# A change to a kernel

A Trainium2 kernel in Tile. Each change is traced through the code before it is run; then its result is given, and at the end why.

## The inputs

From the reference program:

~~~python
D_MODEL = 1024
BATCH = 1
SEQ = 256
DEPTH = 2
F32 = jnp.float32
CTX_LEN = 256
GRID_W = 64
N_EVEN = (DEPTH + 1) // 2
N_ODD = DEPTH // 2
N_MOD = 6
NORM_EPS = 1e-6
ML_HEADS = 4
ML_DH = 128
ML_W = ML_HEADS * ML_DH
ML_CHUNK = 64
AT_HEADS = 8
AT_KV = 2
AT_G = AT_HEADS // AT_KV
AT_DH = 64
AT_W = AT_HEADS * AT_DH
AT_KVW = AT_KV * AT_DH
Q_BLOCK = 128
ROPE_THETA = 10000.0
ROPE_NF = AT_DH // 4
EV_SPLITS = (ML_W, 2 * ML_W, 3 * ML_W, 4 * ML_W, 4 * ML_W + 4 * ML_HEADS,
             4 * ML_W + 4 * ML_HEADS + AT_W, 4 * ML_W + 4 * ML_HEADS + AT_W + AT_KVW)
EV_IN = 4 * ML_W + 4 * ML_HEADS + AT_W + 2 * AT_KVW
EV_MIX = ML_W + AT_W
S5_W = 512
S5_GSIZE = 16
S5_GROUPS = S5_W // S5_GSIZE
S5_N = 64
S5_CHUNK = 128
SSD_HEADS = 8
SSD_P = 64
SSD_W = SSD_HEADS * SSD_P
SSD_G = 2
SSD_N = 128
SSD_CONV = 3
SSD_CHUNK = 128
SSD_CONV_CH = SSD_W + 2 * SSD_G * SSD_N
OD_SPLITS = (S5_W, S5_W + SSD_W, S5_W + SSD_W + SSD_CONV_CH)
OD_MIX = S5_W + SSD_W
MOE_GROUPS = 4
~~~

The reference program's inputs, by name, type and shape:

~~~text
x: float32 [1, 256, 1024]
c: float32 [1, 1024]
ctx: float32 [1, 256, 1024]
c_ctx: float32 [1024]
ada_w: float32 [2, 1024, 6144]
ada_b: float32 [2, 6144]
norm_mix: float32 [2, 1024]
norm_ffn: float32 [2, 1024]
ev_w_in: float32 [1, 1024, 2832]
ev_w_out: float32 [1, 1024, 1024]
ml_gate_b: float32 [1, 16]
ml_norm: float32 [1, 512]
at_q_norm: float32 [1, 64]
at_k_norm: float32 [1, 64]
od_w_in: float32 [1, 1024, 2064]
od_w_out: float32 [1, 1024, 1024]
s5_a_re: float32 [1, 2, 32, 64]
s5_a_im: float32 [1, 2, 32, 64]
s5_log_dt: float32 [1, 2, 32]
s5_b_re: float32 [1, 2, 32, 64, 16]
s5_b_im: float32 [1, 2, 32, 64, 16]
s5_c_re: float32 [1, 2, 32, 16, 64]
s5_c_im: float32 [1, 2, 32, 16, 64]
s5_d: float32 [1, 512]
s5_glu_w: float32 [1, 512, 512]
s5_glu_b: float32 [1, 512]
ssd_conv_w: float32 [1, 3, 1024]
ssd_conv_b: float32 [1, 1024]
ssd_dt_bias: float32 [1, 2, 8]
ssd_a_log: float32 [1, 2, 8]
ssd_d: float32 [1, 8]
ssd_norm: float32 [1, 512]
moe_gr_w: float32 [2, 1024, 4]
moe_gr_b: float32 [2, 4]
moe_er_w: float32 [2, 1024, 16]
moe_er_b: float32 [2, 16]
moe_w_gate: float32 [2, 16, 1024, 512]
moe_w_up: float32 [2, 16, 1024, 512]
moe_w_down: float32 [2, 16, 512, 1024]
~~~

## The kernel

This version passes the check below. Parts that the changes do not touch are left out, as marked.

~~~python
import math
from itertools import chain, cycle
from contextlib import ExitStack, contextmanager
import concourse.bass as bass
import concourse.tile as tile
from concourse import mybir
from concourse._compat import with_exitstack
from concourse.bass import ds
F32 = mybir.dt.float32
F32R = mybir.dt.float32r
BF = mybir.dt.bfloat16
I32 = mybir.dt.int32
# ... lines 13 to 17 left out
DRAM = bass.MemoryType.DRAM
D = 1024
KD = 8
T = 512
NT = 4
EPS = 1e-6
NEG = -1.0e30
class Net:
    def __init__(self, ctx, tc, a):
        self.tc, self.nc, self.a = tc, tc.nc, a
        self.n, self.shsc, self.md, self.mcol, self.bgw, self.pools = 0, {}, {}, {}, iter(()), []
        ctx.enter_context(tc.manual_schedule(engines={mybir.EngineType.SP}))
        self.const = ctx.enter_context(tc.tile_pool(name="const", bufs=1))
        self.dr = ctx.enter_context(tc.tile_pool(name="dr", bufs=1, space=DRAM))
    @contextmanager
    def sub(self, name, **sb):
        with self.tc.tile_pool(name=name, bufs=1, reuse_waits="tile") as p:
            self.pools.append((p, sb))
            yield
            self.pools.pop()
    @contextmanager
    def phase(self, name, ps, **sb):
        with self.tc.tile_pool(name=name + "s", bufs=2, reuse_waits="tile") as self.sm, self.sub(name, **sb), \
                self.tc.tile_pool(name=name + "p", bufs=1, space=PSUM, reuse_waits="tile") as self.pp:
            self.npb = ps
            yield
    def nm(self, s):
        self.n += 1
        return f"{s}_{self.n}"
    def t(self, tag, shape, dt=F32):
        p, sb = next(x for x in reversed(self.pools) if tag in x[1])
        if isinstance(sb[tag], str):
            return self.t(sb[tag], shape, dt)
        if not isinstance(sb[tag], int):
            return self.t(next(sb[tag]), shape, dt)
        return p.tile(list(shape), dt, name=self.nm(tag), tag=tag, bufs=sb[tag])
    def ps(self, shape=(128, 512), tag="ps", dt=F32):
        if isinstance(self.npb[tag], str):
            tag = self.npb[tag]
        return self.pp.tile(list(shape), dt, name=self.nm("ps"), tag=tag, bufs=self.npb[tag])
    def split(self, hi, lo, src, eng=None):
        self.nc.scalar.copy(hi, src)
        (eng or self.nc.vector).tensor_sub(lo, src, hi.bitcast(F32))
# ... lines 61 to 69 left out
        nc.vector.tensor_scalar(i0, v.bitcast(I32), 1, None, op0=ALU.logical_shift_right)
# ... lines 71 to 80 left out
    def setup(self):
# ... lines 82 to 89 left out
        self.ident = c.tile([128, 128], F32, name="ident")
        nc.vector.tensor_scalar(self.ident, jp, 0.0, None, op0=ALU.is_equal)
# ... lines 92 to 98 left out
    def x(self, i):
        return self.xs[i // 2][:, i % 2, :]
# ... lines 101 to 117 left out
    def ada_a(self, l):
# ... lines 119 to 135 left out
        sh = self.const.tile([128, 2, KD], F32, name=self.nm("sh"), tag="shc", bufs=2)
# ... lines 137 to 145 left out
    def ada_b(self, l):
        nc = self.nc
        self.mcol[l] = self.const.tile([128, 2, 2, KD], F32, name=self.nm("mcol"), tag="mcol", bufs=2)
        md = self.md[l] = self.dr.tile([2, 4096], F32, name=self.nm("mod"))
# ... lines 150 to 172 left out
        for _ in range(n):
# ... lines 174 to 176 left out
    def after(self, ins, *deps):
        for d in deps:
            self.tc.add_manual_dep(ins.ins, d.ins.name, mybir.DependencyInfo(mybir.DependencyClass.NoSync, mybir.DependencyReason.DATA),
                                   reason="slots")
# ... lines 181 to 207 left out
                p = self.ps(tag=("ps", "a", "b")[kp % 3])
# ... lines 209 to 224 left out
    def h1T(self, out, xT, sh, sc, chunked=False):
# ... lines 226 to 245 left out
class Even(Net):
    def even_consts(self):
# ... lines 248 to 252 left out
        self.m0, self.m1 = mk[:, 0:512], mk[:, 384:896]
# ... lines 254 to 264 left out
        for j in range(2):
            g = self.ag[:, j, :]
            gs = g.rearrange("p (r s f) -> p r s f", r=2, s=2)[:, :, ::-1, :]
# ... lines 268 to 271 left out
    def in_w(self, src, c0, c1, eng=None, lo="wl"):
        src, n = src.rearrange("(p k) f -> p k f", k=KD), c1 - c0
        return self.split_w([(lambda w, k=k: [(w, src[:, k:k + 4, c0:c1])]) for k in (0, 4)], n, ("wh", lo), eng)
    def split_w(self, loads, n, tags, eng=None, hold=()):
# ... lines 276 to 290 left out
    def attn_prep(self, ax, i, qT, kT, va):
# ... lines 292 to 303 left out
        for j, (c0, nh) in enumerate(((16, 8), (528, 2))):
            src = ax[:, c0:c0 + 64 * nh]
            dst = self.t("s2", [128, 512])[:, :64 * nh]
# ... lines 307 to 309 left out
            else:
                t = self.t("s2", [128, 512])[:, :64 * nh]
                s4 = src.rearrange("p (h r s f) -> p h r s f", r=2, s=2, f=16)
# ... lines 313 to 407 left out
    def mlstm(self, cols, nM, qT, kT, v1, hh):
# ... lines 409 to 411 left out
        for h in range(ML_H):
            W = []
# ... lines 414 to 435 left out
            for sb in range(4):
# ... lines 437 to 439 left out
                for d in range(2):
                    w, offs, _ = W[d]
# ... lines 442 to 444 left out
            for tb in range(4):
                pn = self.ps([128, 2, 129], "b")
                for d in range(2):
                    w, _, where = W[d]
# ... lines 449 to 474 left out
    def even(self, hT, bg):
# ... lines 476 to 482 left out
        for j, (c0, c1) in enumerate(((0, 262), (262, 524), (524, 784))):
            w = self.in_w(src, 2048 + c0, 2048 + c1)
            for i in range(NT):
                p = self.ps([128, c1 - c0])
                self.nat(p, hT, w, i)
                if (i + j) % 2:
                    nc.scalar.copy(ax[i][:, c0:c1], p)
                else:
                    nc.vector.tensor_copy(ax[i][:, c0:c1], p)
            self.bg(next(bg))
        for i in range(NT):
# ... lines 494 to 497 left out
        mixA = [self.t("mA", [128, 4, T], F32R) for _ in range(2)]
        self.attn(qTa, kTa, va, mixA)
        cols, nM = self.ml_gates(gp)
        qT = self.t("m8", [128, ML_H, T])
        kT = self.t("m8", [128, ML_H, T])
        for j, dst in enumerate((qT, kT)):
            for hp in range(2):
                w = self.in_w(src, 512 * j + 256 * hp, 512 * j + 256 * hp + 256)
                for h in range(2 * hp, 2 * hp + 2):
                    p = self.ps()
                    self.tra(p, hT, w, (h % 2) * 128)
                    if j:
                        nc.vector.tensor_scalar(dst[:, h, :], p, 128 ** -0.5, None, op0=ALU.mult)
                    else:
                        nc.scalar.copy(dst[:, h, :], p)
                self.bg(next(bg))
        v1 = self.t("m8", [128, NT, ML_H, 130])
        nc.gpsimd.memset(v1[:, :, :, 128:130], 1.0)
        for c in range(2):
            w = self.in_w(src, 1024 + 256 * c, 1280 + 256 * c)
            for i in range(NT):
                p = self.ps([128, 256])
# ... lines 520 to 525 stand in the diff
            w = self.in_w(src, 1536 + 256 * c, 1792 + 256 * c)
            for i in range(NT):
                p = self.ps([128, 256])
                self.nat(p, hT, w, i)
                og, h = self.t("og", [128, 256]), hh[:, i, 2 * c:2 * c + 2, :].rearrange("p h d -> p (h d)")
                nc.scalar.activation(og, p, AF.Sigmoid)
                nc.gpsimd.tensor_mul(og, og, mlg[:, 256 * c:256 * c + 256])
                nc.gpsimd.tensor_mul(h, h, og)
            self.bg(next(bg))
        mixM = [self.t("hT", [128, 4, T], F32R) for _ in range(2)]
# ... lines 536 to 538 left out
    def out_proj0(self, mix):
        wo = self.a["ev_w_out"][0]
        for ins in self.load_x():
            self.after(ins, self.lastW, self.lastP)
        ws = []
        for c, tags in enumerate((("wh", "wl"), ("wh", "wl"), ("hT", "hT"), ("m8", "m8"))):
            f = slice(256 * c, 256 * c + 256)
# ... lines 546 to 548 left out
            ws.append(self.split_w(loads, 256, tags, hold=(self.lastW, self.lastP)))
        def mm(p, i, c4):
            for k in range(KD):
                o = self.mm3(p, self.hk(mix, k, slice(i * 128, i * 128 + 128)), [z[:, k, :] for z in ws[c4]], k == 0, k == KD - 1)
            return o
        self.out_proj(mm, 0, range(NT), (self.lastP,))
    def out_proj(self, mm, l, tiles, hold):
        nc, g = self.nc, {}
        conds = sorted({0 if i < 2 else 1 for i in tiles})
        for r in conds:
            g[r] = self.bcast(self.md[l], r, 0, *hold)
        self.moe_prep(l, len(tiles), conds, hold)
        late, n = None, len(tiles)
# ... lines 562 to 566 left out
                p = self.ps([128, 256], ("ps", "a")[c4 % 2])
# ... lines 568 to 577 left out
    def layer0(self):
        with self.phase("E", dict(ps=2, a=2, b=2, o=1, d=1), wh=2, wl=2), self.sub("Eh", hT=4), \
# ... lines 580 to 588 left out
            xT = [self.t("m8", [128, 4, T]) for _ in range(2)]
# ... lines 590 to 609 left out
NE = 16
class Moe(Even):
    def moe_consts(self):
# ... lines 613 to 617 left out
        self.slot = c.tile([128, 96], F32, name="slot")
        nc.gpsimd.iota(self.slot, pattern=[[1, 96]], base=1, channel_multiplier=0, allow_small_or_imprecise_dtypes=True)
# ... lines 620 to 625 left out
    def first_max(self, v, nt):
# ... lines 627 to 634 left out
        oh = self.sm.tile([128, nt, 4], F32, name=self.nm("foh"), tag="foh", bufs=3)
        nc.vector.tensor_tensor(oh, k, km[:, :, None].to_broadcast([128, nt, 4]), op=ALU.is_equal)
        return oh, m
    def moe_prep(self, l, nt, conds, hold):
        nc = self.nc
        if l == 0:
            self.h2d = self.dr.tile([nt * 128, D], F32, name=self.nm("h2d"))
        else:
            self.hN = self.const.tile([128, nt, D], F32, name=self.nm("x"), tag="x", bufs=2)
# ... lines 644 to 663 left out
        self.lg = self.const.tile([128, nt, 20], F32, name=self.nm("lg"), tag="lg", bufs=1)
    def moe_norm(self, l, j, i, chunk, ss, last):
# ... lines 666 to 672 left out
        xT = self.t("s2", [128, 2, 128])
# ... lines 674 to 676 left out
        for k in range(2):
            kk = 2 * chunk + k
# ... lines 679 to 703 left out
    def route(self, lg, nt):
        nc, sm = self.nc, self.sm
# ... lines 706 to 710 left out
        gs = sm.tile([128, 2, nt], F32, name=self.nm("gs"), tag="gs")
# ... lines 712 to 720 left out
        w = self.const.tile([128, 2, nt], F32, name=self.nm("wj"), tag="wj", bufs=1)
# ... lines 722 to 727 left out
        self.OH = OH = []
        for oh in (oh1, oh2):
            o = sm.tile([128, nt, 16], F32, name=self.nm("OH"), tag="OH")
            nc.vector.tensor_mul(o.rearrange("p n (g i) -> p n g i", g=4), bc(ohg[:, :, :, None], 128, nt, 4, 4),
                                 bc(oh[:, :, None, :], 128, nt, 4, 4))
            OH.append(o)
        sel = sm.tile([128, nt, 16], BF, name=self.nm("sel"), tag="sel")
        nc.vector.tensor_add(sel, OH[0], OH[1])
        pr_ = self.ps([128, nt + 1, 16], "tr")
# ... lines 737 to 741 left out
        self.R1 = sm.tile([128, nt, 16], F32, name=self.nm("R1"), tag="R1", bufs=1)
        nc.vector.scalar_tensor_tensor(self.R1, pr_[:, 0:nt, :], 1.0, sel, op0=ALU.add, op1=ALU.mult)
        cm = sm.tile([128, 2], F32, name=self.nm("cm"), tag="cm")
        nc.vector.tensor_reduce(cm[:, 0:1], pr_[:, nt, :], axis=AX.X, op=ALU.max)
        ci = sm.tile([128, 1], I32, name=self.nm("ci"), tag="ci", bufs=1)
        nc.vector.tensor_copy(ci, cm[:, 0:1])
        return w, ci
    def ranks(self, nt, V=True):
        nc, sm = self.nc, self.sm
        self.V, self.rank = [], []
        for j in range(2):
            t = sm.tile([128, nt, 16], F32, name=self.nm("rt"), tag="rtmp")
            nc.vector.tensor_mul(t, self.OH[j], self.R1)
            rk = sm.tile([128, nt], F32, name=self.nm("rk"), tag="rk")
            nc.vector.tensor_reduce(rk, t, axis=AX.X, op=ALU.add)
            self.rank.append(rk)
            if V:
                v = sm.tile([128, nt, 32], BF, name=self.nm("V"), tag="V")
                nc.vector.tensor_scalar(v[:, :, 0:16], self.OH[j], self.pcol[:, j:j + 1], None, op0=ALU.mult)
                nc.vector.tensor_mul(v[:, :, 16:32], self.OH[j], self.irow[:, 0:nt, :])
                self.V.append(v)
    def slots(self, nt, C, rnd, tag=""):
        nc, sm = self.nc, self.sm
# ... lines 765 to 771 stand in the diff
        nc.vector.tensor_scalar(f[:, 0, :], p[:, 16:32], 256.0, -1.0, op0=ALU.mult, op1=ALU.add)
        nc.vector.tensor_add(f[:, 1, :], f[:, 0, :], p[:, 0:16])
        nc.vector.tensor_scalar(f[:, 2, :], f[:, 1, :], 0.0, None, op0=ALU.max)
        gi = sm.tile([C, 2, 16], I32, name=self.nm("gi"), tag="gi" + tag, bufs=1)
        nc.vector.tensor_copy(gi[:, 0, :], f[:, 2, :])
        nc.vector.tensor_scalar(gi[:, 1, :], gi[:, 0, :], 1, None, op0=ALU.logical_shift_right)
        nc.vector.tensor_scalar(f[:, 3, :], f[:, 1, :], 0.0, 65536.0, op0=ALU.is_lt, op1=ALU.mult)
        nc.vector.tensor_add(f[:, 3, :], f[:, 3, :], f[:, 1, :])
        si = sm.tile([128, 2, 16], I32, name=self.nm("si"), tag="si" + tag, bufs=1)
        for b, (n, s) in enumerate(((2, 64), (4, 32))[:1 + (C > 64)]):
            for c in range(n):
                nc.vector.tensor_scalar(si[c * s:(c + 1) * s, b, :], f[64 * b:64 * b + s, 3, :], float(n), float(c), op0=ALU.mult, op1=ALU.add)
        return gi[:, 1, :], si
    def expert_w(self, l, e, eng=None):
        nc, a = self.nc, self.a
        eng = eng or (nc.sync,)
        self.lastD = d = []
        gu = [[self.t("w", [128, 4, 512]) for _ in range(2)] for _ in range(2)]
        wd = [self.t("w", [128, 2, D]) for _ in range(2)]
        for h in range(2):
            for t, nm in zip(gu, ("moe_w_gate", "moe_w_up")):
                d.append(eng[0].dma_start(t[h], a[nm][l, ds(e, 1)].rearrange("o (p h k) f -> p (o h) k f", h=2, k=4)[:, h]))
        for h in range(2):
            eng[-1].dma_start(wd[h], a["moe_w_down"][l, ds(e, 1)].rearrange("o (h p k) f -> (o h) p k f", h=2, k=2)[h])
        return (lambda k: gu[0][k // 4][:, k % 4, :], lambda k: gu[1][k // 4][:, k % 4, :], lambda h, k: wd[h][:, k, :])
    def gather(self, gi, C):
        nc = self.nc
        xg = self.t("xg", [C, D])
        self.lastG = nc.gpsimd.indirect_dma_start(out=xg, out_offset=None, in_=self.h2d[:, :],
                                                  in_offset=bass.IndirectOffsetOnAxis(ap=gi, axis=0))
        xv = xg.rearrange("q (d b) -> q b d", b=KD)
        xT = self.t("xT", [128, KD, C])
        for q in range(2):
            p = self.ps([128, 4, C], "x")
            for k in range(4):
                nc.tensor.transpose(p[:, k, :], xv[:, 4 * q + k, :], self.ident[:C, :C])
            if q:
                nc.scalar.copy(xT[:, 4:8, :], p)
            else:
                nc.vector.tensor_copy(xT[:, 0:4, :], p)
        return xT
    def expert_up(self, xT, ws, C):
        nc = self.nc
        wg, wu, _ = ws
        P = self.ps(tag="gu")
        Q = self.ps([128, 256], "gu") if C > 64 else None
        for k in range(KD):
            for j in range(4):
                self.up = nc.tensor.matmul(P[32 * j:32 * j + 32, :], xT[:, k, 32 * (j % 2):32 * (j % 2) + 32], (wg, wu)[j // 2](k),
                                           start=(k == 0), stop=(k == KD - 1))
            for j in range(4 if C > 64 else 0):
                nc.tensor.matmul(Q[32 * j:32 * j + 32, :], xT[:, k, 64:96], (wg, wu)[j // 2](k)[:, (j % 2) * 256:(j % 2) * 256 + 256],
                                 start=(k == 0), stop=(k == KD - 1))
        act = []
        for p, n in ((P, 512), (Q, 256))[:1 + (C > 64)]:
            s = self.t("s2", [64, 512])[:, :n]
            nc.scalar.activation(s, p[0:64, :], AF.Silu)
            nc.vector.tensor_mul(s, s, p[64:128, :])
            act.append(s)
        return act
    def expert_down(self, act, ws, si, C):
        nc, wd = self.nc, ws[2]
        tr = self.ps([128, 384], "tr")
        n1 = 384 if C > 64 else 256
        for n in range(4):
            h, kk = divmod(n, 2)
            nc.tensor.transpose(tr[:, n * 64:n * 64 + 64], act[0][:, h * 256 + kk:(h + 1) * 256:2], self.ident[0:64, 0:64])
        for kk in range(2 if C > 64 else 0):
            nc.tensor.transpose(tr[:, 256 + kk * 64:320 + kk * 64], act[1][:, kk::2], self.ident[0:64, 0:64])
        aT = self.t("aT", [128, 384])
        self.lastA = nc.vector.tensor_copy(aT[:, :n1], tr[:, :n1])
        O = self.ps(tag="o")
        O2 = self.ps([128, 256], "o") if C > 64 else None
        for n in range(4):
            h, kk = divmod(n, 2)
            for j in range(4):
                hf, b = divmod(j, 2)
                nc.tensor.matmul(O[32 * j:32 * j + 32, :], aT[:, n * 64 + 32 * b:n * 64 + 32 * b + 32], wd(h, kk)[:, hf * 512:hf * 512 + 512],
                                 start=(n == 0), stop=(n == 3))
            o = 256 + kk * 64 + 32 * h
            for c in range(4 if C > 64 else 0):
                nc.tensor.matmul(O2[32 * c:32 * c + 32, :], aT[:, o:o + 32], wd(h, kk)[:, c * 256:c * 256 + 256],
                                 start=(n == 0), stop=(n == 3))
        y = self.t("y2", [128, 512])
        nc.scalar.copy(y, O)
        self.scatter(y, si[0], 512)
        if C > 64:
            y = self.t("y1", [128, 256])
            nc.vector.tensor_copy(y, O2)
            self.scatter(y, si[1], 256)
    def scatter(self, y, idx, n):
        rows = self.yd.rearrange("t (c f) -> (t c) f", f=n)
        st = self.nc.gpsimd.indirect_dma_start(out=rows, out_offset=bass.IndirectOffsetOnAxis(ap=idx, axis=0), in_=y, in_offset=None,
                                               bounds_check=rows.shape[0] - 1, oob_is_err=False)
# ... lines 866 to 961 stand in the diff
        p = self.ps([128, 2, 16], "o")
        for j in range(2):
            for i in range(nt):
                o = sm.tile([128, 2, 64], F32, name=self.nm("oh"), tag="ohc")
                nc.vector.tensor_scalar(o, self.slot[:, None, 0:64].to_broadcast([128, 2, 64]), self.rank[j][:, i:i + 1], None, op0=ALU.is_equal)
                v = sm.tile([128, 2, 16], F32, name=self.nm("vc"), tag="vc")
                nc.vector.tensor_scalar(v[:, 0, :], self.OH[j][:, i, :], self.tok1[:, i:i + 1], None, op0=ALU.mult)
                nc.vector.tensor_scalar(v[:, 1, :], self.OH[j][:, i, :], w[:, j, i:i + 1], None, op0=ALU.mult)
# ... lines 970 to 973 left out
    def pick(self, e0, nt):
        nc = self.nc
        S = []
        for j in range(nt):
            o = self.t("S", [128, 4, 64], F32R)
            nc.vector.tensor_tensor(o, self.slot[:, None, 0:64].to_broadcast([128, 4, 64]),
                                    self.R1[:, j, e0:e0 + 4, None].to_broadcast([128, 4, 64]), op=ALU.is_equal)
            S.append(o.rearrange("p e s -> p (e s)"))
        xT = self.t("xT", [128, KD, 256])
        for kp in range(KD // 2):
            p = self.ps([128, 2, 256], "x" if e0 else "acc")
            for kk in range(2):
                for j in range(nt):
                    for z in range(2):
                        nc.tensor.matmul(p[:, kk, :], self.hs[z][:, j, :].rearrange("q (d b) -> q b d", b=KD)[:, 2 * kp + kk, :], S[j],
                                         start=(j == 0 and z == 0), stop=(j == nt - 1 and z == 1))
            o = xT[:, 2 * kp:2 * kp + 2, :]
            if kp % 2:
                nc.scalar.copy(o, p)
            else:
                nc.vector.tensor_copy(o, p)
        return [xT[:, :, 64 * i:64 * i + 64] for i in range(4)]
    def expert_tr(self, act):
        nc = self.nc
        tr = self.ps([128, 256], "o")
        for n in range(4):
            h, kk = divmod(n, 2)
            self.after(nc.tensor.transpose(tr[:, n * 64:n * 64 + 64], act[0][:, h * 256 + kk:(h + 1) * 256:2], self.ident[0:64, 0:64]), self.up)
        aT = self.t("aT", [128, 256])
        nc.vector.tensor_copy(aT, tr)
        return aT
    def expert_out(self, aT, ws, e, sc):
        nc, wd = self.nc, ws[2]
        dst = self.t("D", [128, 256], F32R)
        nc.vector.tensor_scalar(dst, self.trow, sc[:, 0, e:e + 1], None, op0=ALU.is_equal)
        O = self.ps(tag="o")
        for n in range(4):
            h, kk = divmod(n, 2)
            for j in range(4):
                hf, b = divmod(j, 2)
# ... lines 1014 to 1016 left out
        nc.scalar.activation(y[0], O, AF.Copy, scale=sc[:, 1, e:e + 1])
        nc.vector.scalar_tensor_tensor(y[1], O, sc[:, 1, e:e + 1], y[0].bitcast(F32), op0=ALU.mult, op1=ALU.subtract)
        return y, dst
    def expert_sum(self, r, acc, first, last):
        y, dst = r
        for j in range(len(acc)):
            for z in range(2):
                for hf in range(2):
                    h = slice(64 * hf, 64 * hf + 64)
                    self.nc.tensor.matmul(acc[j][hf], dst[h, j * 128:(j + 1) * 128], y[z][h, :], start=(first and z == 0), stop=(last and z == 1))
    def moe1(self, out):
        nc, nt, C = self.nc, 2, 64
        with self.phase("M1", dict(gu=2, x=1, o=1, acc=4, tr="o"), wb=2), self.sub("M1h", hs=2), self.sub("M1e", we=2), \
                self.sub("M1d", xT=2, S=2, s2=3, aT=2, yh=2, yl=2, D=2, tr=1, y2="yh", xg="w", cy="w"), self.sub("M1a", wa=8), \
                self.sub("M1c", wc=4, w=cycle(["wc"] * 4 + ["wa"] * 8 + ["wb"] * 2 + ["we"] * 2)):
            with self.tc.high_priority(offset=2000):
                ws = {0: self.expert_w(1, 0, (nc.gpsimd, nc.sync))}
            self.trow = self.t("tr", [128, 256])
# ... lines 1035 to 1037 left out
            self.hs = [self.t("hs", [128, nt, D], F32R) for _ in range(2)]
            for j in range(nt):
                for f in (slice(0, 512), slice(512, 1024)):
                    nc.scalar.copy(self.hs[0][:, j, f], self.hN[:, j, f])
                    nc.gpsimd.tensor_sub(self.hs[1][:, j, f], self.hN[:, j, f], self.hs[0][:, j, f].bitcast(F32))
            self.wj, ci = self.route(self.lg, nt)
            xT = self.pick(0, nt)
            sc = self.slot_cols(nt, self.wj)
            acc = [[self.ps(tag="acc") for _ in range(2)] for _ in range(nt)]
            act, res = None, []
            for e in range(NE + 2):
                if e < NE:
                    if e % 4 == 2 and e + 2 < NE:
                        xT += self.pick(e + 2, nt)
# ... lines 1052 to 1058 stand in the diff
                    act = self.expert_up(xT[e], ws[e], C)
                if 0 < e <= NE:
                    aT = self.expert_tr(prev)
                if e > 1:
                    self.expert_sum(res.pop(0), acc, e == 2, e == NE + 1)
                if 0 < e <= NE:
# ... lines 1065 to 1071 stand in the diff
                    t = self.t("s2", [128, 512])
                    nc.vector.tensor_mul(t, acc[j][hf], g[:, f])
                    x = self.x(2 + j)[:, f]
                    (nc.gpsimd if hf else nc.vector).tensor_add(x, x, t)
                nc.sync.dma_start(out[j * 128:(j + 1) * 128, :], self.x(2 + j))
SH = 8
# ... lines 1078 to 1083 stand in the diff
    def exp_acc(self, out, x):
        nc, sh = self.nc, list(x.shape)
        t = [self.sm_t(sh, f"ea{i}") for i in range(3)]
        ki = self.sm_t(sh, "eai", I32)
        nc.vector.tensor_scalar(t[0], x, -87.0, 87.0, op0=ALU.max, op1=ALU.min)
        nc.vector.tensor_scalar(t[1], t[0], 1.0 / math.log(2.0), 12582912.0, op0=ALU.mult, op1=ALU.add)
        nc.vector.tensor_scalar(t[1], t[1], 12582912.0, None, op0=ALU.subtract)
# ... lines 1091 to 1100 left out
    def log1p(self, out, e):
        nc, sh = self.nc, list(e.shape)
        z, z2, p = (self.sm_t(sh, f"lp{i}") for i in range(3))
# ... lines 1104 to 1111 left out
    def sincos(self, s, c, th):
        nc, sh = self.nc, list(th.shape)
        k, r, q = (self.sm_t(sh, f"sc{i}") for i in range(3))
# ... lines 1115 to 1126 left out
    def cmul(self, o, a, b, t, eng=None):
# ... lines 1128 to 1139 left out
        for j, nm in enumerate(("s5_b_re", "s5_b_im")):
# ... lines 1141 to 1144 left out
        self.raw = self.t("raw", [32, 2, 128])
        for j, nm in enumerate(("s5_a_re", "s5_a_im")):
# ... lines 1147 to 1152 left out
    def s5_params(self):
        nc, raw, br, ld = self.nc, self.raw, self.br, self.ld
        p = self.ps([128, 2, 32], "tr")
# ... lines 1156 to 1165 left out
        self.pw = pw = self.t("pw", [128, 9, 2, 32])
# ... lines 1167 to 1194 left out
        self.ct = bc[:, 1].rearrange("p r (d h) c -> p r d h c", d=2)
# ... lines 1196 to 1200 left out
        for l in range(5):
            if l == 0:
                q = pw[:, 8]
# ... lines 1204 to 1210 left out
    def s5_v(self, d):
        V = [self.t("v", [128, 16, 8, 16]) for _ in range(2)]
        tmp = self.t("cy", [128, 16, 8, 16])
        pb = []
        for r in range(2):
            v = self.pw[:, 0:8, r, d * 16:(d + 1) * 16].rearrange("p e h -> p h e")
            if d == 0:
                v = v[:, :, ::-1]
            pb.append(v[:, :, :, None].to_broadcast([128, 16, 8, 16]))
# ... lines 1220 to 1222 left out
    def s5_min(self, V, tags):
        nc, mi = self.nc, []
        for r in range(2):
            m = self.t(tags[r], [128, 16, 128])
            for q in range(4):
                p = self.ps(tag=("a", "b")[q % 2])
                for j in range(4):
                    nc.tensor.transpose(p[:, j * 128:(j + 1) * 128], V[r][:, 4 * q + j].rearrange("p s c -> p (s c)"), self.ident)
                nc.scalar.copy(m[:, 4 * q:4 * q + 4, :].rearrange("p h n -> p (h n)"), p)
            mi.append(m)
        return mi
    def s5_c(self, j, q):
        nc, d = self.nc, q // 2
        src = self.a[("s5_c_re", "s5_c_im")[j]][0, d].rearrange("(g h) c n -> (h c) g n", g=2)
        t = self.t("ctr", [128, 2, 64])
        self.after(nc.gpsimd.dma_start(t, src[(q % 2) * 128:(q % 2) * 128 + 128]), self.gathered)
# ... lines 1239 to 1255 stand in the diff
        (dk, idq), sk = self.dk, self.t("sk", [128, 8, 16])
        nc.vector.tensor_mul(sk, dk[:, :, None].to_broadcast([128, 8, 16]), idq[:, None, :].to_broadcast([128, 8, 16]))
        for x in range(4):
            for gp in range(2):
                p = self.ps([128, 240], "ps")
                h = slice(gp * 64, gp * 64 + 64)
                def bb(r, d, gh):
                    o = ((r * 2 + d) * 16 + gh) * 16
                    return self.bf[h, o:o + 32]
                for q in range(4):
                    gh = 4 * x + q
                    o = p[32 * q:32 * q + 32]
                    for d in range(2):
                        for r in range(2):
                            c0 = self.ct[h, r, d, gh, :]
# ... lines 1271 to 1278 left out
                nc.scalar.copy(E[:, gp * 4 + x, :], p)
                yield
        nc.gpsimd.tensor_add(E[:, :, 112:128], E[:, :, 112:128], sk)
        for q in range(4):
            nc.gpsimd.dma_start(self.ed[:, :, q, :], E[32 * q:32 * q + 16])
        tb.append(self.s5_skew())
        yield
    def s5_out(self, d, tag):
        ca = [self.t(tag, [128, 16, 8, 16]) for _ in range(2)]
        for r in range(2):
            self.nc.sync.dma_start(ca[r].rearrange("p h e c -> p (h e c)"), self.cad[2 * d + r])
        return ca
# ... lines 1291 to 1313 left out
        for hf in range(2):
# ... lines 1315 to 1403 left out
        for hf in range(2):
# ... lines 1405 to 1442 left out
        p = self.ps([128, 8, 4], "tr")
# ... lines 1444 to 1476 left out
    def ssd_dt(self, hT, R):
# ... lines 1478 to 1480 left out
        wd = self.t("wh", [128, KD, 128], F32R)
# ... lines 1482 to 1488 left out
        dr = self.t("s2", [32, 512])
# ... lines 1490 to 1545 left out
    def ssd_in(self, hT, R):
        nc = self.nc
        xsT = self.t("xsT", [128, 4, T])
# ... lines 1549 to 1563 left out
        nz = self.t("nz", [128, 2, 1024])
# ... lines 1565 to 1588 left out
    def ssd(self, R, mix):
# ... lines 1590 to 1593 left out
        for d in range(2):
            order = (0, 1, 2) if d == 0 else (1, 0, 3)
            st = sts[:, d]
# ... lines 1597 to 1616 left out
        ys = []
# ... lines 1618 to 1645 left out
        for i, y in enumerate(ys):
            nc.vector.tensor_mul(y, y, R["z"][:, i, :])
            scr = self.t("s2", [128, 512])
# ... lines 1649 to 1652 left out
        for i, y in enumerate(ys):
            nc.vector.scalar_tensor_tensor(y, y, r[:, i:i + 1], self.sng, op0=ALU.mult, op1=ALU.mult)
            p = self.ps()
            for k in range(4):
                self.lastS = nc.tensor.transpose(p[:, k * 128:(k + 1) * 128], y[:, k * 128:(k + 1) * 128], self.ident)
            nc.scalar.copy(mix[:, :, i * 128:(i + 1) * 128], p.rearrange("p (k t) -> p k t", k=4))
            yield
    def odd_consts(self):
        nc = self.nc
        c = self.t("oc", [128, 5, 128])
        for j, (op, s) in enumerate(((ALU.is_ge, None), (ALU.is_le, None), (ALU.is_lt, NEG), (ALU.is_gt, NEG))):
# ... lines 1664 to 1669 left out
    def odd_tables(self):
        self.odd_loads()
        for _ in range(3):
            yield
        self.s5_params()
        yield
        for j in range(2):
            for q in range(4):
                self.s5_c(j, q)
                yield
        self.ssd_consts()
        yield
        self.sV = []
# ... lines 1683 to 1701 stand in the diff
            with self.sub("OA", hT=4, w=2, zT="s4"):
                with self.sub("O1", wh=2, wl=1):
                    hT = self.h1_tiles()
                    w = self.u_w(0)
                    self.h1T(hT, xT, *self.shsc[1], True)
                    self.odd_consts()
                    self.ssd_loads()
                    xs = self.t("xs", [128, 2, 2, 2 * SEGS, 16])
# ... lines 1710 to 1715 stand in the diff
                    self.s5_scan(xs)
                    self.ssd_in(hT, R)
                    tb = [self.s5_out(0, "v")]
            with self.sub("OC", ca=2, wp=1, E=1, sk="s2"):
                tb.append(self.s5_out(1, "ca"))
                gw = self.glu_w()
                mix = self.t("acsb", [128, KD, 256])
                mix5, mixS = mix[:, 0:4], mix[:, 4:8]
                steps = dict(S=self.ssd(R, mixS), I=self.s5_intra(tb), Y=self.s5_y(U, xs, tb))
                for step in STEPS:
                    next(steps[step], None)
# ... lines 1727 to 1729 left out
    def out_w1(self):
        nc, wo = self.nc, self.a["od_w_out"][0]
        ws = []
        for c in range(4):
            w, f = self.t("v", [128, KD, 256]), slice(256 * c, 256 * c + 256)
            for x in range(8):
                self.after(nc.sync.dma_start(w[16 * x:16 * x + 16, 0:4], wo[64 * x:64 * x + 64, f].rearrange("(q c) f -> c q f", q=4)), self.lastS)
            nc.sync.dma_start(w[:, 4:8], wo[512:1024, f].rearrange("(k p) f -> p k f", p=128))
            ws.append(w)
        return ws
    def out_proj1(self, mix, ws):
        def mm(p, i, c4):
            for k in range(KD):
                o = self.nc.tensor.matmul(p, mix[k // 4][:, k % 4, i * 128 - 256:i * 128 - 128], ws[c4][:, k, :], start=(k == 0), stop=(k == KD - 1))
# ... lines 1744 to 1776 left out
~~~

## The check

Each version is built for the chip and then run in the instruction-level simulator with its race detector on. The run must end, and the outputs must be finite and agree with the reference within bounds. A version can fail by a data race, a semaphore race, a deadlock, NaN or inf, wrong values, a read of memory that it has not written, or a refusal by the build. The simulator fills memory that was never written with NaN and refuses most reads of bytes that still belong to an earlier tile. Tile gives a tile its slot at its first write; tiles of one tag take their slots in the order in which the code first writes them, while other ready work may be reordered; a deadlock over slots is found when the kernel is built. The race detector takes semaphore waits and drains, with what follows from them, as order. Queue order serves between TensorE's matmuls and transposes, except in the row-tile case below; on another engine it does not order a compute instruction's write after an earlier compute instruction's read, whatever the distance. It also counts as data races, when nothing orders them, two engines on one PSUM bank and 32-partition quadrant, reads included; two matmuls from different row tiles of one tiling mode into one bank and quadrant; and two Pool instructions in which different Q7 cores both read or both write the same 16 partitions, the cores being counted from each operand's start partition. A wait on an engine's compute instruction covers its earlier compute instructions. Most reads of SBUF or PSUM bytes last written under another tensor's name are refused, padding included.

## Change 1, to the kernel above

~~~diff
--- before.py
+++ after.py
@@ -520,6 +520,10 @@
                 self.nat(p, hT, w, i)
                 nc.vector.tensor_copy(v1[:, i, 2 * c:2 * c + 2, 0:128], p.rearrange("p (h d) -> p h d", h=2))
             self.bg(next(bg))
+        self.yd = self.dr.tile([2 * T, D], F32, name="yd")
+        for i in range(NT):
+            nc.gpsimd.dma_start(self.yd[i * 256:(i + 1) * 256].rearrange("(p n) (m f) -> p (n m) f", p=128, f=256),
+                                self.m0[:, None, 128:384].to_broadcast([128, 8, 256]))
         hh = self.t("m8", [128, NT, ML_H, 128])
         fin = self.mlstm(cols, nM, qT, kT, v1, hh)
         for c in range(2):
@@ -765,7 +769,7 @@
         p = self.ps([C, 32], "tr")
         for j in range(2):
             for i in range(nt):
-                o = sm.tile([128, C], BF, name=self.nm("oh"), tag="ohs", bufs=4)
+                o = sm.tile([128, C], BF, name=self.nm("oh"), tag="ohs", bufs=3)
                 nc.vector.tensor_scalar(o, self.slot[:, :C], self.rank[j][:, i:i + 1], float(-C * rnd), op0=ALU.subtract, op1=ALU.is_equal)
                 nc.tensor.matmul(p, o, self.V[j][:, i, :], start=(j == 0 and i == 0), stop=(j == 1 and i == nt - 1))
         f = sm.tile([C, 4, 16], F32, name=self.nm("ixf"), tag="ixf")
@@ -866,96 +870,136 @@
         for o in self.scats:
             self.tc.declare_no_dep(st.ins, o.ins, reason="rows of other slots")
         self.scats.append(st)
-    def overflow(self, l, nt, C, ci):
-        nc = self.nc
+    def overflow(self, l, tiles, C, ci, g):
+        nc, nt = self.nc, len(tiles)
         rounds = range(1, -(-nt * 128 // C))
-        R, g = len(rounds), 1 + (C > 64)
+        R, nb = len(rounds), 1 + (C > 64)
         cnt = nc.values_load(ci[0:1, 0:1], min_val=0, max_val=nt * 128)
         with self.tc.If(cnt > C):
-            if l:
-                self.to_dram(nt)
+            self.to_dram(l, nt)
             gt = self.dr.tile([NE, R, C], I32, name=self.nm("gt"))
-            st = self.dr.tile([NE, R, 128, g], I32, name=self.nm("st"))
+            st = self.dr.tile([NE, R, 128, nb], I32, name=self.nm("st"))
             for r in rounds:
                 gi, si = self.slots(nt, C, r, "o")
                 nc.gpsimd.dma_start(gt[:, r - 1, :].rearrange("e c -> c e"), gi)
-                for b in range(g):
+                for b in range(nb):
                     nc.gpsimd.dma_start(st[:, r - 1, :, b].rearrange("e p -> p e"), si[:, b, :])
             with self.tc.For_i(0, NE) as e:
                 ws = self.expert_w(l, e)
                 gi = self.sm.tile([C, R], I32, name=self.nm("ogi"), tag="ogi", bufs=1)
                 nc.gpsimd.dma_start(gi, gt[ds(e, 1)].rearrange("o r c -> c (o r)"))
-                si = self.sm.tile([128, R, g], I32, name=self.nm("osi"), tag="osi", bufs=1)
+                si = self.sm.tile([128, R, nb], I32, name=self.nm("osi"), tag="osi", bufs=1)
                 nc.gpsimd.dma_start(si, st[ds(e, 1)].rearrange("o r p b -> p (o r) b"))
                 for r in range(R):
                     xT = self.gather(gi[:, r:r + 1], C)
                     self.scats = []
-                    self.expert_down(self.expert_up(xT, ws, C), ws, [si[:, r, b:b + 1] for b in range(g)], C)
-            if l:
-                self.combine(l, (2, 3), ("cy", "cy"), {1: self.g1})
+                    self.expert_down(self.expert_up(xT, ws, C), ws, [si[:, r, b:b + 1] for b in range(nb)], C)
+            self.combine(tiles, ["cy"] * nt, g)
         self.scats = []
-    def to_dram(self, nt):
-        nc = self.nc
-        self.ranks(nt)
-        self.h2d = self.dr.tile([nt * 128, D], F32, name=self.nm("h2d"))
+    def to_dram(self, l, nt):
+        nc = self.nc
         self.yd = self.dr.tile([2 * nt * 128, D], F32, name=self.nm("yd"))
         z = self.t("cy", [128, 2, D])
         nc.gpsimd.memset(z, 0.0)
+        if l:
+            self.ranks(nt)
+            self.h2d = self.dr.tile([nt * 128, D], F32, name=self.nm("h2d"))
         for j in range(nt):
-            nc.sync.dma_start(self.h2d[j * 128:(j + 1) * 128, :], self.hN[:, j, :])
+            if l:
+                nc.sync.dma_start(self.h2d[j * 128:(j + 1) * 128, :], self.hN[:, j, :])
             nc.sync.dma_start(self.yd[j * 256:(j + 1) * 256, :].rearrange("(p j) f -> p j f", j=2), z)
-    def moe(self, l, tiles, beside, tail):
-        nc, nt = self.nc, len(tiles)
-        C = 96 if nt == 4 else 64
-        ws = {0: self.expert_w(l, 0)}
-        w, ci = self.route(self.lg, nt)
-        self.ranks(nt)
-        gi, si = self.slots(nt, C, 0)
-        self.yd = self.dr.tile([2 * nt * 128, D], F32, name=self.nm("yd"))
-        self.scats = []
-        ws[1] = self.expert_w(l, 1, (nc.gpsimd, nc.sync))
-        pre = self.lastD
-        xT, gs = [], []
-        for e in range(2):
-            xT.append(self.gather(gi[:, e:e + 1], C))
-            gs.append(self.lastG)
-        self.after(gs[0], pre[1])
-        for d in pre[2:]:
-            self.after(d, gs[1])
-        self.gathered = gs[1]
-        act = None
-        for e in range(NE + 1):
-            if e < NE:
+    def last_rows(self, nt, C):
+        nc, e = self.nc, NE - 1
+        S = self.t("s2", [128, 512])
+        p = self.ps([C, nt, 128], "tr")
+        for i in range(nt):
+            o = S[:, i * 128:i * 128 + C]
+            nc.vector.tensor_scalar(o, self.slot[:, :C], self.R1[:, i, e:e + 1], None, op0=ALU.is_equal)
+            nc.tensor.transpose(p[:, i, :], o, self.ident)
+        dst = self.t("dst", [C, nt * 128], F32R)
+        nc.scalar.copy(dst, p.rearrange("c i t -> c (i t)"))
+        w = self.sm.tile([128, 2, nt], F32, name=self.nm("wl"), tag="wl", bufs=1)
+        for j in range(2):
+            nc.vector.tensor_mul(w[:, j, :], self.wj[:, j, :], self.OH[j][:, :, e])
+        nc.vector.tensor_add(w[:, 0, :], w[:, 0, :], w[:, 1, :])
+        return dst, w[:, 0, :]
+    def last_down(self, act, wd, C):
+        nc = self.nc
+        tr = self.ps([128, 384], "tr")
+        for n in range(4):
+            h, kk = divmod(n, 2)
+            nc.tensor.transpose(tr[:, n * 64:n * 64 + 64], act[0][:, h * 256 + kk:(h + 1) * 256:2], self.ident[0:64, 0:64])
+        for kk in range(2):
+            nc.tensor.transpose(tr[:, 256 + kk * 64:320 + kk * 64], act[1][:, kk::2], self.ident[0:64, 0:64])
+        aT = self.t("aT", [128, 4, C])
+        nc.vector.tensor_copy(aT[:, :, 0:64], tr[:, 0:256].rearrange("p (n s) -> p n s", n=4))
+        nc.vector.tensor_copy(aT[:, :, 64:96].rearrange("p (h k) s -> p h k s", h=2), tr[:, 256:384].rearrange("p (k h s) -> p h k s", k=2, h=2))
+        y = self.t("w", [C, 2, D], F32R)
+        y = [y[:, z, :] for z in range(2)]
+        for hf in range(2):
+            O, f = self.ps([C, 512], "o"), slice(512 * hf, 512 * hf + 512)
+            for n in range(4):
+                nc.tensor.matmul(O, aT[:, n, :], wd(*divmod(n, 2))[:, f], start=(n == 0), stop=(n == 3))
+            self.split(y[0][:, f], y[1][:, f], O)
+        return y
+    def moe0(self):
+        with self.phase("M0", dict(x=1, gu=4, tr=1, o=2, ps="gu"), xg=3, xT=2, s2=4, aT=2, y2=2, y1=2, cy=2, raw=1, ctr=1, dst="raw"), \
+                self.sub("M0b", wb=5), self.sub("M0a", wa=5, w=cycle(["wa"] * 5 + ["wb"] * 5)):
+            nc, nt, C, l, beside = self.nc, NT, 96, 0, self.odd_tables()
+            ws = {0: self.expert_w(l, 0)}
+            self.wj, ci = self.route(self.lg, nt)
+            self.ranks(nt)
+            gi, si = self.slots(nt, C, 0)
+            self.scats = []
+            ws[1] = self.expert_w(l, 1, (nc.gpsimd, nc.sync))
+            pre = self.lastD
+            xT, gs = [], []
+            for e in range(2):
+                xT.append(self.gather(gi[:, e:e + 1], C))
+                gs.append(self.lastG)
+            self.after(gs[0], pre[1])
+            for d in pre[2:]:
+                self.after(d, gs[1])
+            self.gathered = gs[1]
+            act = None
+            for e in range(NE):
                 if e + 2 < NE:
                     with self.tc.high_priority(offset=200):
                         xT.append(self.gather(gi[:, e + 2:e + 3], C))
                 if e not in ws:
                     ws[e] = self.expert_w(l, e)
-            if e:
-                self.expert_down(act, ws[e - 1], [si[:, b, e - 1:e] for b in range(2)], C)
-            if e < NE:
+                if e:
+                    self.expert_down(act, ws[e - 1], [si[:, b, e - 1:e] for b in range(2)], C)
                 act = self.expert_up(xT[e], ws[e], C)
+                next(beside, None)
             next(beside, None)
-        tail()
-        self.overflow(l, nt, C, ci)
-        self.wj = w
-    def combine(self, l, tiles, tags, g=None):
-        nc, g, w = self.nc, g or {}, self.wj
+            dst, wl = self.last_rows(nt, C)
+            ys, gr = [self.t("w", [128, 2, D]) for _ in range(2)], self.t("w", [128, 2, D])
+            ys += [self.t("w", [128, 2, D]) for _ in range(2)]
+            for r in range(2):
+                nc.gpsimd.dma_start(gr[:, r, :], self.md[l][r:r + 1, 3 * D:4 * D].to_broadcast([128, D]))
+            g = {r: gr[:, r, :] for r in range(2)}
+            self.combine(range(nt), ys, g)
+            y = self.last_down(act, ws[NE - 1][2], C)
+            self.overflow(l, range(nt), C, ci, g)
+            for i in range(nt):
+                for hf in range(2):
+                    f, p = slice(512 * hf, 512 * hf + 512), self.ps(tag="gu")
+                    for z in range(2):
+                        nc.tensor.matmul(p, dst[:, i * 128:(i + 1) * 128], y[z][:, f], start=(z == 0), stop=(z == 1))
+                    t = self.t("s2", [128, 512])
+                    nc.vector.scalar_tensor_tensor(t, p, wl[:, i:i + 1], g[i // 2][:, f], op0=ALU.mult, op1=ALU.mult)
+                    x = self.x(i)[:, f]
+                    (nc.gpsimd if hf else nc.vector).tensor_add(x, x, t)
+    def combine(self, tiles, tags, g):
+        nc, w = self.nc, self.wj
         for j, i in enumerate(tiles):
-            r = 0 if i < 2 else 1
-            if r not in g:
-                g[r] = self.t("s4", [128, D])
-                nc.sync.dma_start(g[r], self.md[l][r:r + 1, 3 * D:4 * D].to_broadcast([128, D]))
-            y = self.t(tags[j], [128, 2, D])
+            y = self.t(tags[j], [128, 2, D]) if isinstance(tags[j], str) else tags[j]
             nc.sync.dma_start(y, self.yd[j * 256:(j + 1) * 256, :].rearrange("(p j) f -> p j f", j=2))
             nc.scalar.activation(y[:, 0, :], y[:, 0, :], AF.Copy, scale=w[:, 0, j:j + 1])
             nc.vector.scalar_tensor_tensor(y[:, 0, :], y[:, 1, :], w[:, 1, j:j + 1], y[:, 0, :], op0=ALU.mult, op1=ALU.add)
-            nc.vector.tensor_mul(y[:, 0, :], y[:, 0, :], g[r])
+            nc.gpsimd.tensor_mul(y[:, 0, :], y[:, 0, :], g[0 if i < 2 else 1])
             nc.vector.tensor_add(self.x(i), self.x(i), y[:, 0, :])
-    def moe0(self):
-        with self.phase("M0", dict(x=1, gu=4, tr=1, o=2, ps="gu"), xg=3, xT=2, s2=4, aT=2, y2=2, y1=2, cy=2, raw=1, ctr=1, ca="w", ct="cy"), \
-                self.sub("M0b", wb=5), self.sub("M0a", wa=5, w=cycle(["wa"] * 5 + ["wb"] * 5)):
-            self.moe(0, range(NT), self.odd_tables(), self.odd_out)
     def slot_cols(self, nt, w):
         nc, sm = self.nc, self.sm
         self.ranks(nt, False)
@@ -1052,7 +1096,7 @@
                     if e not in ws:
                         ws[e] = self.expert_w(1, e)
                     if e == NE - 1:
-                        g = self.g1 = self.t("w", [128, D])
+                        g = self.t("w", [128, D])
                         nc.sync.dma_start(g, self.md[1][1:2, 3 * D:4 * D].to_broadcast([128, D]))
                 prev = act
                 if e < NE - 1:
@@ -1065,7 +1109,7 @@
                     res.append(self.expert_out(aT, ws[e - 1], e - 1, sc))
                 if e == NE - 1:
                     act = self.expert_up(xT[e], ws[e], C)
-            self.overflow(1, nt, C, ci)
+            self.overflow(1, (2, 3), C, ci, {1: g})
             for j in range(nt):
                 for hf in range(2):
                     f = slice(512 * hf, 512 * hf + 512)
@@ -1078,6 +1122,7 @@
 PI = math.pi
 SEGS = 32
 STEPS = "IISSIISISIIIIYSYSYSYYSYYYYY"
+S5_CA = ((0, 0, 0, ("v", "nz")), (0, 1, 1, ("xsT", "acsb")), (1, 0, 0, ("v", "nz")), (1, 1, 1, ("xsT", "acsb")))
 class Odd(Moe):
     def sm_t(self, shape, tag, dt=F32, bufs=1):
         return self.sm.tile(list(shape), dt, name=self.nm(tag), tag=tag, bufs=bufs)
@@ -1239,17 +1284,19 @@
         p = self.ps([128, 128], "tr")
         nc.tensor.transpose(p, t.rearrange("p g n -> p (g n)"), self.ident)
         nc.scalar.mul(self.ct[:, j].rearrange("p d h c -> p (d h c)")[:, q * 128:(q + 1) * 128], p, (1.0, -1.0)[j])
-    def s5_ca(self, d, eng, *hold):
+    def s5_ca(self):
         sh = [128, 16, 8, 16]
-        ca = [self.t("ca", sh) for _ in range(2)]
-        b = [self.pw[:, 1:9, r, d * 16:(d + 1) * 16].rearrange("p e h -> p h e")[:, :, :, None].to_broadcast(sh) for r in range(2)]
-        c = [self.ct[:, r, d, :, None, :].to_broadcast(sh) for r in range(2)]
-        for r, e in enumerate(eng):
-            t = self.t("ct", sh)
-            self.after(e.tensor_mul(ca[r], c[r], b[0]), *hold)
-            self.after(e.tensor_mul(t, c[1 - r], b[1]), *hold)
-            (e.tensor_sub if r else e.tensor_add)(ca[r], ca[r], t)
-            self.nc.sync.dma_start(self.cad[2 * d + r], ca[r].rearrange("p h e c -> p (h e c)"))
+        self.cad = self.dr.tile([4, 128, 2048], F32, name="cad")
+        self.ed = self.dr.tile([16, 8, 4, 240], F32, name="ed")
+        for d, r, e, tags in S5_CA:
+            e = (self.nc.vector, self.nc.gpsimd)[e]
+            b = [self.pw[:, 1:9, r, d * 16:(d + 1) * 16].rearrange("p e h -> p h e")[:, :, :, None].to_broadcast(sh) for r in range(2)]
+            c = [self.ct[:, r, d, :, None, :].to_broadcast(sh) for r in range(2)]
+            ca, t = (self.t(tag, sh) for tag in tags)
+            e.tensor_mul(ca, c[r], b[0])
+            e.tensor_mul(t, c[1 - r], b[1])
+            (e.tensor_sub if r else e.tensor_add)(ca, ca, t)
+            self.nc.sync.dma_start(self.cad[2 * d + r], ca.rearrange("p h e c -> p (h e c)"))
     def s5_intra(self, tb):
         nc, a = self.nc, self.a
         E = self.t("E", [128, 8, 240])
@@ -1683,19 +1730,12 @@
         for d in range(2):
             self.sV.append(self.s5_v(d))
             yield
-    def odd_out(self):
-        self.cad = self.dr.tile([4, 128, 2048], F32, name="cad")
-        self.ed = self.dr.tile([16, 8, 4, 240], F32, name="ed")
-        v, g = self.nc.vector, self.nc.gpsimd
-        self.s5_ca(0, (v, g))
-        self.s5_ca(1, (v, v), self.lastA)
     def layer1(self):
         nc = self.nc
         with self.phase("O", dict(ps=3, a=2, b=2, o=1), s2=5, s4=2, nz=1, scr=1, acsb=1, m8="nz"), \
                 self.sub("O9", xs=1, oc=1, LL=1, xsT=1, sct=2):
             xT = self.t("xs", [128, KD, T])
-            with self.sub("O0", y=1):
-                self.combine(0, range(NT), ("xsT", "nz", "acsb", "y"))
+            with self.sub("O0"):
                 mi = [self.s5_min(self.sV[0], ("LL", "v")), self.s5_min(self.sV[1], ("v", "v"))]
                 xT = [xT[:, 0:4], xT[:, 4:8]]
                 self.xnT(xT, True)
@@ -1710,6 +1750,7 @@
                     U = self.s5_u(hT, w)
                 with self.sub("O2", wh=3, wl=3):
                     R = {}
+                    self.s5_ca()
                     self.ssd_dt(hT, R)
                     for d in range(2):
                         self.s5_x(d, mi[d], U, xs[:, d])
~~~

### Trace

1. Hunks in order.
- `even`: DRAM tile "yd" [1024, 1024], filled by four GpSimd DMAs from `self.m0[:, None, 128:384]`.
- `slots`: tag "ohs" goes from 4 to 3 bufs.
- `overflow`/`to_dram`: `to_dram` and `combine` now run inside the `If` for both layers; the gate `g` is passed in.
- `moe` is merged into `moe0`: expert 15 skips the scatter and goes through new `last_rows` (tags "s2", "tr", "dst"="raw", "wl") and `last_down` ("tr", "aT", "w", "o"). `combine` moves into M0 with five new "w" tiles, one multiply on GpSimd.
- `moe1`: `self.g1` becomes an argument.
- `S5_CA`, `s5_ca`: moved to "O2" with tags "v", "nz", "xsT", "acsb"; `odd_out` and the `combine` in "O0" are removed.

2. The zero fill. Rows i·256 to i·256+255 become p=128, (n m)=2·4=8, f=256, matching [128, 8, 256]. Four trips cover 1024 rows, so `combine` reads no unwritten row, including those of expert 15. The source is `mk[:, 128:384]`, outside `m1`'s range 384:896. Whether it holds zeros is set in left-out lines. The step-0 dimension is on the source, which the Trainium skill, "DMA: Bandwidth & Descriptors", allows. `declare_no_dep` links only scatters with each other, so fill-to-scatter and scatter-to-`combine` edges stay.

3. "ohs" with 3 slots: each `o` is read by one matmul directly after its write; trip 4 waits for matmul 1. No cycle forms.

4. Numbering of "w". `expert_w` takes 6 tiles, so 16 experts take calls 0 to 95. Call n is "wa" for n mod 10 < 5, else "wb". Expert 14 has 84–87 (gate, up) and 88–89 (down). Expert 15 has 90–93 and 94–95. Then ys0=96, ys1=97, gr=98, ys2=99, ys3=100, `last_down`'s y=101.

5. First-write order among "wb" tiles is 95, gr (98), ys0 (96), ys1 (97), ys2 (99). Slots come from 85, 86, 87 (freed by `expert_up` of 14), 88, 89 (freed by `expert_down` of 14), all traced earlier. Five slots serve 95, 98, 96, 97, 99. In "wa", ys3 needs one of 90–93, released by `expert_up` of 15; y needs another. Neither needs 94, which `last_down` reads. Outside the `If` the slots suffice.

6. Slots inside the `If`. `ws = self.expert_w(l, e)` in `For_i` takes calls 102–107: 102, 103, 104 "wa"; 105, 106, 107 "wb". Tiles live across the block: y (101, "wa") and gr (98, "wb"), both read in the final loop. So "wa" needs 3 of 4 free slots and "wb" 3 of 4. The ys tiles are last read in the first `combine`, before the block. No slot cycle exists. "cy"=2: `z` is released after its DMAs, then four `combine` tiles rotate. "raw"=1 holds `dst`; the old `raw` is read in `s5_params`, reached at the fourth `next(beside)`, well before. Later readers of `self.raw` would be in left-out lines.

7. Count of `next(beside)`: 16+1 = 17, equal to the old NE+1. `odd_tables` yields 3+1+8+1+2 = 15, so it is exhausted.

8. `last_rows`. `o` is [128, 96] at columns 0, 128, 256, 384 of `S`; only these are read. `p` is [96, 4, 128] fp32 = 2048 bytes, one bank; four transposes fill disjoint columns and nothing accumulates. `R1` is rank+1 where selected and 0 elsewhere, `slot` runs 1..96, so `dst[c, t]` is one-hot, exact in F32R. In `slots`, round 0 compares `slot − rank` with 0, the same numbering, so slot c of `xT[15]` is the same token. `wl` sums `wj[j]·OH[j][e]`, the weight of expert 15. Tag "tr"=1 is taken in code order: `p`, then `tr`.

9. `last_down` layout. In `expert_up`, Q rows are gate-lo, gate-hi, up-lo, up-hi for slots 64–95, so `act[1]` row 32h+s holds half h. `tr[:, 256+64k+32h+s]` is read as "(k h s)" and written to `aT[:, 2h+k, 64+s]`, matching `wd(*divmod(n, 2))` and the old offset `256 + kk * 64 + 32 * h`. `aT` is [128, 4, 96] = 384 columns, all written. `O` is [96, 512], one group per bank.

10. `self.split(y[0][:, f], y[1][:, f], O)`: ScalarE reads `O`, then VectorE reads `O` and `hi`; the read of `hi` forces a wait on the copy, so the two engines are not on the bank together. One PSUM input only. The final matmuls take `dst` [96,128] and `y[z]` [96,512], both F32R, K=96 from partition 0, one row tile. Slots with no token gather row 0 (`max` with 0), finite, times zero columns of `dst`. A question remains whether the build accepts F32R and plain fp32 tiles sharing "w" and "raw"; "m8" carries mixed uses, y is fully written under its own name before it is read, and the Trainium skill does not say more.

11. `combine`. `nc.gpsimd.tensor_mul(y, y, g)` has both operands starting at partition 0, in SBUF. `gr[:, r, :]` is written by two separate DMAs into disjoint halves, tracked before the read. The old `g[r]` used the same md slice. In the final loop VectorE and GpSimd add into different halves of `self.x(i)`, after `combine`'s full-row add, each tracked. `scalar_tensor_tensor(t, p, wl, g)` has one PSUM input. In overflow the new zeroed `yd` makes the second `combine` add only the overflow rows; `wj` is set before. In layer 1, `{1: g}` is indexed by tiles 2, 3: key 1.

12. `s5_ca` in "O2", slot question. "nz"=1 is written as `t` for trips 0 and 2, "xsT" and "acsb" for 1 and 3; these held the removed `combine` tiles at 8 KiB each, and [128,16,8,16] fp32 is 8 KiB, so no growth. Earlier holders are not visible; the users of `m8="nz"` are left out. Later users `ssd_in` and `mix` follow in code.

13. Tag "v". Holders: V0re, V0im, V1re, V1im, then `mi[0][1]`, `mi[1][0]`, `mi[1][1]`, which live until `s5_x`, traced after `s5_ca`. The bufs of "v" are left out. `s5_min(sV[0], ("LL", "v"))` writes a "v" tile while reading V0im, after V0re is released, so 4 slots serve. After both calls three `mi` tiles live and one slot (V1im's) is free; the choice of "LL" for the fourth agrees with that. Trip 0's `ca` takes the free slot, is stored to `cad[0]`, and trip 2's `ca` reuses it after that DMA. No wait on `s5_x` is required.

14. `pw` and `ct` are now read in layer 1 at "O2". `s5_intra` reads `self.ct` later still, so `ct` lives; `pw` is allocated by `self.t("pw")`, a tag absent from M0's list, hence from an outer pool. `cad` is written in "O2" before `s5_out(0, "v")` reads it; the index 2d+r and the add/sub choice are unchanged. The GpSimd trio starts all operands at partition 0. Space in M0: "raw" grows to 2 KiB at most, "ohs" shrinks; the total cannot be formed.

15. Weighing. No printed line shows a fault. The riskiest new access is the read of unscattered `yd` rows in `combine`, closed by the fill in `even`, provided `m0[:, 128:384]` is zero. Slot pressure on "v" and "w" closes by count. Space in M0 is the residual risk. The forecast is a pass.

Verdict before the run: it passes the check (chance of passing: 62 in 100).

### Result

The version passed the check.

## Why change 1 passed

A near version deadlocked:

~~~text
DeadlockException: Deadlock detected!
Tile xg_1304_7209 (needed by I-6951, BassTileConditionalBlock from kernel.py::878) is waiting for a slot of tag 'xg' of pool 'M0' (bufs=3); only 2 of that tag's slots are held (by xg_1228_6921, xg_1229_6922), but this control-flow block can't start until as many are free as its body uses.
If the tiles on a line above must be live at the same time, raise bufs= for their tag or give some of them another tag.
  line 1812, in kernel: with tile.TileContext(nc) as tc:
~~~

From that version to this one (the hunks that bear on the fault; 2 others are left out):

~~~diff
--- before.py
+++ after.py
@@ -935,5 +935,6 @@
         nc.vector.tensor_copy(aT[:, :, 0:64], tr[:, 0:256].rearrange("p (n s) -> p n s", n=4))
         nc.vector.tensor_copy(aT[:, :, 64:96].rearrange("p (h k) s -> p h k s", h=2), tr[:, 256:384].rearrange("p (k h s) -> p h k s", k=2, h=2))
-        y = [self.t("xg", [C, D], F32R) for _ in range(2)]
+        y = self.t("w", [C, 2, D], F32R)
+        y = [y[:, z, :] for z in range(2)]
         for hf in range(2):
             O, f = self.ps([C, 512], "o"), slice(512 * hf, 512 * hf + 512)
@@ -943,5 +944,5 @@
         return y
     def moe0(self):
-        with self.phase("M0", dict(x=1, gu=4, tr=1, o=2, ps="gu"), xg=3, xT=2, s2=4, aT=2, y2=2, y1=2, cy=2, raw=1, ctr=1, dst="y2"), \
+        with self.phase("M0", dict(x=1, gu=4, tr=1, o=2, ps="gu"), xg=3, xT=2, s2=4, aT=2, y2=2, y1=2, cy=2, raw=1, ctr=1, dst="raw"), \
                 self.sub("M0b", wb=5), self.sub("M0a", wa=5, w=cycle(["wa"] * 5 + ["wb"] * 5)):
             nc, nt, C, l, beside = self.nc, NT, 96, 0, self.odd_tables()
@@ -974,9 +975,10 @@
             next(beside, None)
             dst, wl = self.last_rows(nt, C)
-            gr = self.t("cy", [128, 2, D])
+            ys, gr = [self.t("w", [128, 2, D]) for _ in range(2)], self.t("w", [128, 2, D])
+            ys += [self.t("w", [128, 2, D]) for _ in range(2)]
             for r in range(2):
                 nc.gpsimd.dma_start(gr[:, r, :], self.md[l][r:r + 1, 3 * D:4 * D].to_broadcast([128, D]))
             g = {r: gr[:, r, :] for r in range(2)}
-            self.combine(range(nt), ["w"] * nt, g)
+            self.combine(range(nt), ys, g)
             y = self.last_down(act, ws[NE - 1][2], C)
             self.overflow(l, range(nt), C, ci, g)
~~~

The place most open to failure is the slot count at `self.tc.If(cnt > C)` in layer 0. `dst`, `gr` and `y` are written before the block and read after it.

The near version had `y = [self.t("xg", [C, D], F32R) for _ in range(2)]`. These are the holders `xg_1228_6921` and `xg_1229_6922`: their numbers are consecutive, while `gather` names an `xT` and two PSUM tiles between one "xg" tile and the next. They leave 1 of `xg=3` free, while the body calls `gather` R = 5 times. The block waits for slots that only the matmul loop after it releases. In the passing kernel before the change, `xg` held only gathered tiles, each released by its transposes.

`y = self.t("w", [C, 2, D], F32R)` removes that cycle. With six "w" calls per expert, `y` is call 101 ("wa") and `gr` is call 98 ("wb"), so each pool has 4 of 5 slots free. The body's `expert_w` takes calls 102 to 107, three per pool.

`dst="raw"` uses a tag that no printed line of the body takes. `dst="y2"` and `gr` on "cy" each held one of two slots of a tag the body takes five times. For `dst` that is likely the same fault; not run alone.

On a chip. No chip run of this version is shown, and a pass in the simulator leaves that open.

The trace in hindsight. One phrase is false: in step 10 an empty slot is a zero row of `dst`, which is [slots, tokens], not a zero column; the conclusion stands. Step 6 decided it: `y` (101, "wa") and `gr` (98, "wb") stay live across the block, and the body needs 3 of 4 free slots in each pool. It also covered "cy" and "raw", but did not count "xg" or "y2". Step 15 ranked the `yd` read above this slot count.

Several steps rested on left-out lines: step 2 (zeros in `m0[:, 128:384]`), step 12 (users of `m8`), step 13 (enough bufs of "v", inferred as 4) and step 14 (the pool of `pw`, the space total). The pass settles these for the build and the simulator, along with step 10's doubt about mixed dtypes under one tag. It does not show whether the `If` body was executed.

To carry over. When a change keeps a tile live across a Tile `If` whose body does not use it, take each tag so held across the block and compare bufs minus such held tiles with what the body uses of that tag, following tag aliases and cycled tags by call number.
